# A change to a kernel

A Trainium2 kernel in raw Bass. Each change is traced through the code before it is run; then its result is given, and at the end why.

## The inputs

From the reference program:

~~~python
D_MODEL = 1024
BATCH = 1
SEQ = 512
DEPTH = 2
HEAD_DIM = 64
BLOCK = 128
A_HEADS = 8
A_KV = 2
WINDOW = 128
B_HEADS = 8
B_KV = 2
GRID_W = 64
C_WIDTH = 512
C_GROUPS = 4
C_GROUP_DIM = C_WIDTH // C_GROUPS
CHUNK = 128
N_BRANCH = 3
BRANCH_WIDTH = 512
ROPE_THETA = 10000.0
MEM_LEN = 256
X_HEADS = 4
X_HEAD_DIM = 128
X_WIDTH = X_HEADS * X_HEAD_DIM
D_FF = 2816
CONV_W = 3
ALPHA = (2 * DEPTH) ** 0.25
BETA = (8 * DEPTH) ** -0.25
LN_EPS = 1e-5
RMS_EPS = 1e-6
A_Q_W = A_HEADS * HEAD_DIM
A_KV_W = A_KV * HEAD_DIM
B_Q_W = B_HEADS * HEAD_DIM
B_KV_W = B_KV * HEAD_DIM
IN_SIZES = (A_Q_W, A_KV_W, A_KV_W, B_Q_W, B_KV_W, B_KV_W, 2 * C_WIDTH, N_BRANCH * D_MODEL)
D_IN = sum(IN_SIZES)
EPS = 1e-6
D_FF_2 = 4 * D_MODEL
N_EVEN = (DEPTH + 1) // 2
N_ODD = DEPTH // 2
BLOCK_Q = 128
REL_BUCKETS = 32
REL_MAX_DIST = 128
N_BIAS_HEADS = 8
SSD_D_INNER = D_MODEL
SSD_HEAD_DIM = 64
SSD_HEADS = SSD_D_INNER // SSD_HEAD_DIM
SSD_GROUPS = 4
SSD_STATE = 128
SSD_CONV = 4
RET_HEADS = 4
def setup_inputs(seed=0):
    out = dict(first_inputs(seed))
    for name, value in second_inputs(seed + 1).items():
        if name != "x":
            out[name + "_2"] = value
    return out
def setup_inputs(seed=0):
    import zlib
    import numpy as np
    out = dict(_drawn_inputs(seed))
    spreads = {}
    factors = {'b_gate': 4.392,
     'a_sink': 24.671,
     'b_q_gain': 8.0,
     'b_k_gain': 8.0,
     'c_ln_g': 8.0,
     'c_ln_b': 8.0,
     'c_bs': 8.0,
     'f_conv_b': 4.881,
     'e_conv_b_2': 5.837,
     'e_D_2': 16.477,
     'o_sinks_2': 8.0}
    for name, (base, spread) in spreads.items():
        noise = np.random.default_rng([zlib.crc32(name.encode()), seed]).standard_normal(out[name].shape)
        drawn = base * np.exp(spread * noise) if base else spread * noise
        out[name] = jnp.asarray(drawn.astype(out[name].dtype))
    for name, factor in factors.items():
        out[name] = (out[name] * factor).astype(out[name].dtype)
    return out
~~~

## The kernel

This version passes the check below. Parts that the changes do not touch are left out, as marked.

~~~python
from contextlib import ExitStack
import math
import numpy as np
import concourse.bass as bass
from concourse import mybir
ALU = mybir.AluOpType
ACT = mybir.ActivationFunctionType
AX = mybir.AxisListType.X
F32 = mybir.dt.float32
F32R = mybir.dt.float32r
ds = bass.ds
P = 128
S = 512
D = 1024
KD = D // P
NB = S // P
# ... lines 17 to 28 left out
HWIDE = 512
TT = 24
# ... lines 31 to 52 stand in the diff
    pos = np.arange(S, dtype=np.float32)
    f = np.float32
    def table(d, parts, where):
# ... lines 56 to 62 stand in the diff
    ropes += table(32, P, lambda p: row if p % 64 < 32 else col)
    ropes += table(128, P, lambda p: pos)
    ropes = np.stack(ropes, 1)
    band = np.zeros((P, 3 * P), np.float32)
    j = np.arange(3 * P)
    band[np.abs(i[:, None] - (j[None] - P)) > P] = NEG
    diag = np.where(i[None] >= i[:, None], 0.0, NEG).astype(np.float32)
    dist = 511 - np.arange(640)
    dpos = np.maximum(dist, 0)
    logd = np.log(np.maximum(dpos, 1).astype(f) / f(16)) / f(math.log(8.0)) * f(16)
    bucket = np.where(dpos < 16, dpos, np.minimum(16 + logd.astype(np.int32), 31))
    onehot = (np.arange(32)[:, None] == bucket[None]).astype(f)
    bmask = np.zeros((2, 8, 640), f)
    bmask[:, :, dist < 0] = NEG
    bmask[1, :, dist >= 128] = NEG
    lg = np.log(1.0 - 2.0 ** (-5.0 - np.arange(4)))
# ... lines 79 to 92 left out
def build(nc, a, out, bias_dram):
    ctx = ExitStack()
    with ctx:
# ... lines 96 to 103 left out
        T = sb("tiles", [P, TT, S])
        MAT = sb("mats", [P, len(CONSTS), P])
        M = {n: MAT[:, i, :] for i, n in enumerate(CONSTS)}
        T2 = sb("work", [P, 8, S])
        with nc.sbuf_tensor("split_tiles", [P, RT, S], F32R) as R:
            pass
        RF = sb("plain_tiles", [P, RT, S])
# ... lines 111 to 113 left out
        prm = sb("params", [P, 112])
# ... lines 115 to 118 left out
        G = ctx.enter_context(nc.psum_tensor("gemm", [P, 2, S], F32))
        Q = ctx.enter_context(nc.psum_tensor("scores", [P, 4, S], F32))
# ... lines 121 to 127 stand in the diff
            sem[f"w_landed{i}"] = s_
        class Engine:
            def __init__(self, kind, eng, waits):
                self.kind, self.eng = kind, eng
                self.ticks = {n: 0 for n in names}
                self.landed = [0] * WRING
                self.raw_free = [None] * WRING
                self.loads, self.units = 0, 0
                self.bank_freed = [None, None]
                self.params_in, self.tables_in, self.rows_in = {}, {}, {}
                self.x_ready, self.x_done = None, 0
                self.early, self.prepared = [], None
                self.sp, self.pool, self.act, self.dve, self.pe = (eng if kind == k else None for k in
                                                                   ("sp", "pool", "act", "dve", "pe"))
                self.seen = Seen([(n, 16 if "landed" in n or n == "out_stored" else 1) for n in waits])
            def tick(self, name, by=1):
                self.ticks[name] += by
                return self.ticks[name]
# ... lines 146 to 150 left out
        def issue_fetch(me, w, n, cols):
            s = me.loads % WRING
            me.loads += 1
            me.landed[s] += 16
# ... lines 155 to 159 left out
        def split_piece(me, s, landed, c0, n):
# ... lines 161 to 164 left out
            if me.pool:
                if c0 == 0:
                    me.pool.wait_ge(w_landed[s], landed)
# ... lines 168 to 174 left out
        def unit(me, w, K, src, bank, cols=P, N=S, ready=None, begin=True, end=True, between=None):
            s, landed = fetch(me, w, K * cols, cols)
# ... lines 177 to 187 left out
                            me.pe.wait_ge(sem["dve_step"], ready[k])
# ... lines 189 to 201 left out
        def prepare_pair(me, weights, K):
            raw = [fetch(me, w, K * P, P) for w in weights]
# ... lines 204 to 227 left out
                        me.pe.wait_ge(sem["dve_step"], ready[k])
# ... lines 229 to 238 left out
        def long_unit(me, w, K, src, bank, ready=None, between=None):
            first = WMAX
            unit(me, w[:, 0:first, :], first, src, bank, ready=ready, end=False, between=between)
            return unit(me, w[:, first:K, :], K - first, lambda k: src(first + k), bank,
                        ready=ready and ready[first:], begin=False)
# ... lines 244 to 247 left out
        def wcols(w, lead, k0, K, c0, cols=P):
            v = w if lead is None else w[ds(lead, 1)].rearrange("a r c -> (a r) c") if not isinstance(lead, int) \
# ... lines 250 to 254 left out
        def split_tiles(me, z, hi, lo):
# ... lines 256 to 260 left out
            if me.kind == "act":
                me.eng.wait_ge(sem["dve_to_act"], me.seen("dve_to_act"))
                me.eng.activation(hi, z, ACT.Copy).then_inc(sem["act_done"], 1)
                me.eng.wait_ge(sem["act_done"], me.seen("act_done"))
# ... lines 265 to 270 stand in the diff
            def calls():
# ... lines 272 to 280 left out
        def rstd(me, src, dst, scale, eps):
            if me.dve:
                me.dve.tensor_scalar(dst, src, scale, eps, ALU.mult, ALU.add).then_inc(sem["dve_done"], 1)
# ... lines 284 to 286 left out
            if me.act:
                me.act.wait_ge(sem["dve_to_act"], me.seen("dve_to_act"))
                me.act.activation(dst, dst, ACT.Sqrt).then_inc(sem["act_done"], 1)
                me.act.wait_ge(sem["act_done"], me.seen("act_done"))
                me.act.sem_inc(sem["act_to_dve"], 1)
            if me.dve:
                me.dve.reciprocal(dst, dst).then_inc(sem["dve_done"], 1)
                me.dve.wait_ge(sem["dve_done"], me.seen("dve_done"))
        def softmax(me, maps, nk, scale, bias, pm, sink=None, nmap=4):
# ... lines 296 to 336 left out
        def turn(me, pm, pt, nkb, nmap=4):
# ... lines 338 to 365 left out
        def mod_unit(me, l, i, free):
            which, piece, k = i // 24, i % 24 // KD, i % KD
            acc = O[:].rearrange("p t n -> p (t n)")
            s_, landed = fetch(me, a["mod_w_2"][l, which][k * P:(k + 1) * P, piece * D:(piece + 1) * D]
# ... lines 370 to 375 left out
                    me.dve.wait_ge(sem["dve_step"], free)
                    me.dve.wait_ge(sem["act_step"], me.mod_kept if i else me.c_ready)
                    me.dve.tensor_scalar(acc, W32[:, s_, :], c_act[:, 0:1], None, ALU.mult).then_inc(sem["dve_step"], 1)
                else:
                    me.dve.wait_ge(sem["dve_step"], me.mod_last)
                    me.dve.scalar_tensor_tensor(acc, W32[:, s_, :], c_act[:, k:k + 1], acc, ALU.mult,
                                                ALU.add).then_inc(sem["dve_step"], 1)
# ... lines 383 to 386 left out
                    me.act.wait_ge(sem["dve_step"], read)
                    if i >= KD:
                        me.act.wait_ge(sem["pe_step"], me.mod_summed)
                    me.act.activation(T2[:, 4:6, :], O[:], ACT.Copy).then_inc(sem["act_step"], 1)
# ... lines 391 to 395 left out
                me.pe.wait_ge(sem["act_step"], me.mod_kept)
                for t in range(8):
                    last = mm(me, Q[:, 0, t:t + 1], T2[:, 4 + t // 4, t % 4 * P:t % 4 * P + P], M["ones"][:, 0:1])
                last.then_inc(sem["pe_step"], 1)
            if me.dve:
                me.dve.wait_ge(sem["pe_step"], me.mod_summed)
                me.dve.tensor_copy(MD[:, n:n + 8], Q[:, 0, 0:8]).then_inc(sem["dve_step"], 1)
# ... lines 403 to 409 left out
                me.dve.wait_ge(sem["dve_step"], start - 1)
                me.dve.sem_inc(sem["dve_step"], 1)
            if me.act:
                me.act.wait_ge(sem["dve_step"], start)
# ... lines 414 to 446 left out
                        me.act.wait_ge(sem["dve_step"], mul[q - 2])
                    me.act.wait_ge(sem["unit_done"], done)
                    me.act.activation(acc, o, ACT.Identity, bias=c["f_conv_b"][:, tile:tile + 1],
                                      scale=kc[1]).then_inc(sem["act_step"], 1)
                left, right = me.tick("dve_step"), me.tick("dve_step")
                if me.dve:
                    me.dve.wait_ge(sem["act_step"], first)
                    me.dve.scalar_tensor_tensor(acc[:, 1:S], o[:, 0:S - 1], kc[0], acc[:, 1:S], ALU.mult,
                                                ALU.add).then_inc(sem["dve_step"], 1)
                    me.dve.wait_ge(sem["dve_step"], left)
                    me.dve.scalar_tensor_tensor(acc[:, 0:S - 1], o[:, 1:S], kc[2], acc[:, 0:S - 1], ALU.mult,
                                                ALU.add).then_inc(sem["dve_step"], 1)
# ... lines 459 to 465 left out
                    me.act.wait_ge(sem["dve_step"], ready[0])
                    me.act.activation(ga, ga, ACT.Gelu).then_inc(sem["act_step"], 1)
                mul[q] = me.tick("dve_step")
                if me.dve:
                    me.dve.wait_ge(sem["act_step"], gelu)
                    me.dve.wait_ge(sem["dve_step"], ready[1])
                    me.dve.tensor_tensor(h, ga, gb, ALU.mult).then_inc(sem["dve_step"], 1)
# ... lines 473 to 476 left out
                    me.act.wait_ge(sem["dve_step"], mul[q])
                    me.act.activation(hi, h, ACT.Copy).then_inc(sem["act_step"], 1)
                low[q] = me.tick("dve_step")
                if me.dve:
                    me.dve.wait_ge(sem["act_step"], high[q])
                    me.dve.tensor_tensor(lo, h, hi.bitcast(F32), ALU.subtract).then_inc(sem["dve_step"], 1)
# ... lines 483 to 507 left out
                        me.dve.wait_ge(sem["act_step"], me.x_done)
                        me.dve.scalar_tensor_tensor(X[:, j, :], X[:, j, :], scale, G[:, j % 2, :], ALU.mult,
                                                    ALU.add).then_inc(sem["dve_step"], 1)
# ... lines 511 to 527 left out
                me.dve.wait_ge(sem["pe_step"], me.part_mean)
                me.dve.wait_ge(sem["dve_step"], after)
                me.dve.tensor_tensor(X[:, j, :], X[:, j, :], O[:, 0, :], ALU.subtract).then_inc(sem["dve_step"], 1)
            me.square_made[j] = me.tick("act_step")
            if me.act:
                me.act.wait_ge(sem["dve_step"], moved)
                me.act.activation(norm_square(j), X[:, j, :], ACT.Square).then_inc(sem["act_step"], 1)
# ... lines 535 to 542 left out
                        me.dve.wait_ge(sem["dve_step"], added)
                        me.dve.tensor_tensor(total if j == first - 1 else O[:, 0, :],
                                             X[:, 0, :] if j == 1 else O[:, 0, :],
                                             X[:, j, :], ALU.add).then_inc(sem["dve_step"], 1)
# ... lines 547 to 549 left out
                        me.dve.wait_ge(sem["dve_step"], summed)
                        me.dve.tensor_scalar(total, total, KD / first, None, ALU.mult).then_inc(sem["dve_step"], 1)
# ... lines 552 to 556 left out
                    me.dve.wait_ge(sem["dve_step"], moved)
                    me.dve.tensor_tensor(total, X[:, first, :] if j == first + 1 else total,
                                         X[:, j, :], ALU.add).then_inc(sem["dve_step"], 1)
# ... lines 560 to 562 left out
                me.pe.wait_ge(sem["dve_step"], me.part_total)
                mm(me, O[:, 0, :], M["mean"], T[:, 13, :]).then_inc(sem["pe_step"], 1)
# ... lines 565 to 572 left out
                    me.pe.wait_ge(sem["act_step"], me.square_made[j])
# ... lines 574 to 579 left out
                    done.then_inc(sem["pe_step"], 1)
# ... lines 581 to 586 left out
                    me.act.wait_ge(sem["pe_step"], me.squares_read[j - 4])
                me.act.activation(sq, tile, ACT.Square).then_inc(sem["act_step"], 1)
# ... lines 589 to 594 left out
                    me.pe.wait_ge(sem["act_step"], me.squares_made[i])
# ... lines 596 to 598 left out
                    last.then_inc(sem["pe_step"], 1)
        def centred_norm(me, g, b, first, fills, hand_over=False):
# ... lines 601 to 605 left out
                me.pe.wait_ge(sem["dve_step"], me.rest_total)
                for q in range(4):
                    last = mm(me, Q[32 * q:32 * q + 32, 2, 0:P], M["mean"][:, 0:32], total[:, q * P:(q + 1) * P])
                last.then_inc(sem["pe_step"], 1)
            if me.act:
                me.act.wait_ge(sem["pe_step"], shift)
                me.act.activation(s_, Q[:, 2, 0:P], ACT.Square).then_inc(sem["act_step"], 1)
# ... lines 613 to 615 left out
                mm(me, Q[:, 3, :], M["mean"], total).then_inc(sem["pe_step"], 1)
# ... lines 617 to 619 left out
                me.dve.wait_ge(sem["act_step"], squared)
                me.dve.wait_ge(sem["pe_step"], me.squares_summed)
                me.dve.scalar_tensor_tensor(s_, O[:, 1, 0:P], 1e-5, s_, ALU.add,
                                            ALU.subtract).then_inc(sem["dve_step"], 1)
            if me.act:
                me.act.wait_ge(sem["dve_step"], spread_var)
                me.act.activation(s_, s_, ACT.Sqrt, scale=1024.0).then_inc(sem["act_step"], 1)
            if me.dve:
                me.dve.wait_ge(sem["act_step"], root)
                me.dve.reciprocal(s_, s_).then_inc(sem["dve_step"], 1)
# ... lines 630 to 634 left out
                        me.dve.wait_ge(sem["pe_step"], centre)
                    me.dve.tensor_tensor(X[:, j, :], X[:, j, :], Q[:, 3, :], ALU.subtract).then_inc(sem["dve_step"], 1)
# ... lines 637 to 975 left out
        def second_tables(me):
# ... lines 977 to 1005 left out
            scaled, moved = me.tick("dve_step"), me.tick("dve_step")
# ... lines 1007 to 1021 left out
        def modulation(me, last):
            four = MD[:].rearrange("p (s c) -> p s c", c=24)
            gains = PB[:, 185:249].rearrange("p (s c) -> p s c", c=16)
            moved, pre, post = me.tick("dve_step"), me.tick("dve_step"), me.tick("dve_step")
# ... lines 1026 to 1045 left out
        def pre_norm(me, s_):
# ... lines 1047 to 1053 left out
            scaled, high = {}, {}
# ... lines 1055 to 1072 left out
        def post_norm(me, s_, then, following=None):
# ... lines 1074 to 1079 left out
            scaled, added = {}, {}
# ... lines 1081 to 1113 left out
        def mixer(me, l):
            c = PRM[l]
            zi = lambda n: wcols(a["w_in"], l, 0, KD, n * P)
            Aq, Ak, Av = T[:, 0:4, :], T[:, 4:6, :], T[:, 6, :].rearrange("p (c f) -> p c f", c=NB)
            Bq, Bk, Bv = T[:, 9:13, :], T[:, 13:15, :], T[:, 15, :].rearrange("p (c f) -> p c f", c=NB)
# ... lines 1119 to 1125 left out
            if l == 0:
                layer_columns(me, 0)
                me.c_ready = me.tick("act_step")
                if me.act:
                    me.act.wait_ge(sem["c_landed"], 32)
                    me.act.activation(c_act, c_act, ACT.Silu).then_inc(sem["act_step"], 1)
                if me.pe:
                    me.pe.wait_ge(sem["mats_landed"], 16)
            fresh = me.tick("dve_step")
            if me.dve:
                me.dve.wait_ge(sem["params"], me.rows_in[l])
                me.dve.wait_ge(sem["dve_step"], me.params_in[l])
                me.dve.wait_ge(sem["tables"], me.tables_in[l])
# ... lines 1139 to 1141 left out
            def gelu_unit(n, dst, bank, done=None):
                done = done or unit(me, zi(n), KD, xs, bank)
                made = me.tick("act_step")
                if me.act:
                    me.act.wait_ge(sem["unit_done"], done)
                    me.act.activation(dst, G[:, bank, :], ACT.Gelu).then_inc(sem["act_step"], 1)
                me.bank_freed[bank] = ("act_step", made)
                return made
            def rope_in(bank, done, dst, cos, sin, tmp, gain, after):
                turned, kept = me.tick("dve_step"), me.tick("dve_step")
# ... lines 1152 to 1158 stand in the diff
                    else:
                        me.dve.scalar_tensor_tensor(tmp, G[:, bank, :], gain, sin, ALU.mult,
                                                    ALU.mult).then_inc(sem["dve_step"], 1)
                        me.dve.scalar_tensor_tensor(dst, G[:, bank, :], gain, cos, ALU.mult,
# ... lines 1163 to 1182 stand in the diff
                   for j in range(4)]
            parts, turned_at, made_q = {}, {}, {}
            def a_unit(i):
# ... lines 1186 to 1194 stand in the diff
                me.pe.wait_ge(sem["act_step"], g_v[3])
                for j in range(4):
                    last = mm(me, O[:, 0, :], M["mean"], V[:, j, :], j == 0, j == 3)
# ... lines 1198 to 1204 left out
            for j in range(4):
                moved = me.tick("dve_step")
# ... lines 1207 to 1210 left out
                if me.act:
                    me.act.wait_ge(sem["dve_step"], moved)
# ... lines 1213 to 1215 left out
            w_turned, w_kept = me.tick("pe_step"), me.tick("act_step")
            if me.pe:
                me.pe.wait_ge(sem["tables"], me.tables_in[l])
# ... lines 1219 to 1221 left out
            if me.act:
                me.act.wait_ge(sem["pe_step"], w_turned)
                me.act.activation(wsT, Q[:, 0, :], ACT.Copy).then_inc(sem["act_step"], 1)
# ... lines 1225 to 1247 left out
            affine = []
            for j in range(4):
                scaled = me.tick("dve_step")
                if me.dve:
                    me.dve.tensor_tensor(V[:, j, :], V[:, j, :], T[:, 23, :], ALU.mult).then_inc(sem["dve_step"], 1)
                affine.append(me.tick("act_step"))
                if me.act:
                    me.act.wait_ge(sem["dve_step"], scaled)
                    me.act.activation(V[:, j, :], V[:, j, :], ACT.Identity, bias=c["c_ln_b"][:, j:j + 1],
                                      scale=c["c_ln_g"][:, j:j + 1]).then_inc(sem["act_step"], 1)
# ... lines 1258 to 1261 left out
            if me.act:
                me.act.wait_ge(sem["unit_done"], done)
                me.act.activation(T2[:, 3, :], G[:, 1, :], ACT.Copy).then_inc(sem["act_step"], 1)
# ... lines 1265 to 1284 stand in the diff
            vn_made = []
# ... lines 1286 to 1292 stand in the diff
                vn_made.append(me.tick("act_step"))
                if me.act:
                    me.act.wait_ge(sem["pe_step"], turned)
                    me.act.activation(T2[:, 4 + g, :], Q[:, g, :], ACT.Copy).then_inc(sem["act_step"], 1)
# ... lines 1297 to 1313 left out
            def c_gated(g):
# ... lines 1315 to 1320 left out
                if me.act:
                    me.act.wait_ge(sem["dve_step"], gated)
                    me.act.activation(R[:, 8 + g, :], V[:, g, :], ACT.Copy).then_inc(sem["act_step"], 1)
# ... lines 1324 to 1334 left out
            scored, turned, kept, valued, split, biased_at, made_exp, diag_made = {}, {}, {}, {}, {}, {}, {}, {}
            b_ready = {}
# ... lines 1337 to 1341 left out
            def scores(s):
                blk, pr, g, kb, nkb = place(s)
                qt, kd = (Aq, Ak) if s < 16 else (Bq, Bk)
# ... lines 1345 to 1358 stand in the diff
                                  kd[64 * m:64 * m + 64, g, kb * P:(kb + nkb) * P])
                    last.then_inc(sem["pe_step"], 1)
            def peak(s):
# ... lines 1362 to 1384 left out
                if me.act:
                    me.act.wait_ge(sem["dve_step"], steps[-1])
                    for m in range(2):
# ... lines 1388 to 1390 left out
                        else:
                            me.act.activation(probs[:, m, :], logits[:, m, :], ACT.Exp, bias=nm[:, m:m + 1],
                                              scale=rq[:, blk, 2 * pr + m:2 * pr + m + 1],
# ... lines 1394 to 1453 left out
            pending, o1_free, bparts, gates = {}, {"dve": 0}, {}, {}
# ... lines 1455 to 1476 left out
            def gate_in(n, d, s, bank):
                raw = me.tick("dve_step")
# ... lines 1479 to 1504 left out
            def finish(s):
# ... lines 1506 to 1514 left out
                elif s == 1:
                    b_ready["vraw"] = me.tick("act_step")
                    if me.act:
                        me.act.wait_ge(sem["unit_done"], pending[s])
                        me.act.activation(T[:, 19, :], G[:, 1, :], ACT.Copy).then_inc(sem["act_step"], 1)
                    me.bank_freed[1] = ("act_step", b_ready["vraw"])
                elif s < 6:
                    i, bank = s - 2, s % 2
                    squared = me.tick("act_step")
                    if me.act:
                        me.act.wait_ge(sem["unit_done"], pending[s])
                        if i >= 2:
                            me.act.wait_ge(sem["pe_step"], bparts["stat", i - 2])
# ... lines 1528 to 1531 left out
                    bparts[i] = rope_in(bank, pending[s], Bq[:, i, :], cosB, sinB, T[:, 23, :], c["gains"][:, 0:1],
                                        bparts["rot"])
                elif s < 14:
                    gate_in(2, s - 6, s, s % 2)
                elif s < 18:
                    for h in range(2):
                        branch_in(2, 2 * (s - 14) + h, pending[s][h], h)
                elif s < 26:
                    gate_in(0, s - 18, s, s % 2)
                elif s < 30:
                    for h in range(2):
                        branch_in(0, 2 * (s - 26) + h, pending[s][h], h)
                elif s < 38:
# ... lines 1545 to 1555 stand in the diff
                        me.pe.wait_ge(sem["dve_step"], split[s - 1])
                        for b in range(NB):
                            last = mm(me, O[:, 0, 256 + 8 * b + 2 * i:258 + 8 * b + 2 * i],
                                      T[:, 16 + i % 2, b * P:(b + 1) * P], M["pair"][:, 0:P:64])
                        last.then_inc(sem["pe_step"], 1)
                    if i == 3:
                        eps, root, rec, scaled = (me.tick("dve_step"), me.tick("act_step"), me.tick("dve_step"),
                                                  me.tick("dve_step"))
                        flat = st[:, 16:48]
                        if me.dve:
                            me.dve.wait_ge(sem["pe_step"], bparts["stat", i])
                            me.dve.tensor_scalar(flat, O[:, 0, 256:288], 1.0, 1e-6, ALU.mult,
                                                 ALU.add).then_inc(sem["dve_step"], 1)
                        if me.act:
                            me.act.wait_ge(sem["dve_step"], eps)
                            me.act.activation(flat, flat, ACT.Sqrt).then_inc(sem["act_step"], 1)
                        if me.dve:
                            me.dve.wait_ge(sem["act_step"], root)
# ... lines 1574 to 1580 stand in the diff
                    if me.pe:
                        me.pe.wait_ge(sem["dve_step"], b_ready["k1"])
                        me.pe.wait_ge(sem["act_step"], b_ready["sqk"])
                        mm(me, O[:, 1, :], M["pair"], T[:, 18, :]).then_inc(sem["pe_step"], 1)
# ... lines 1585 to 1588 left out
                    if me.act:
                        me.act.wait_ge(sem["dve_step"], eps)
                        me.act.activation(T[:, 18, :], T[:, 18, :], ACT.Sqrt).then_inc(sem["act_step"], 1)
                    o1_free["dve"] = eps
                    b_ready["rootk"] = root
                elif s == 2:
                    rec, scaled = me.tick("dve_step"), me.tick("dve_step")
                    if me.dve:
                        me.dve.wait_ge(sem["act_step"], b_ready["rootk"])
                        me.dve.reciprocal(T[:, 18, :], T[:, 18, :]).then_inc(sem["dve_step"], 1)
# ... lines 1599 to 1619 stand in the diff
                    if me.act:
                        me.act.wait_ge(sem["pe_step"], flipped)
                        me.act.activation(T[:, 15, :], O[:, 1, :], ACT.Copy).then_inc(sem["act_step"], 1)
                    b_ready["v"] = v_made
# ... lines 1624 to 1691 left out
        def mlp(me, layer, tables=None):
# ... lines 1693 to 1725 left out
            def down(first, last):
                split_at = [low[q] for q in range(first, last)]
                for j in range(KD):
                    make = unit if last - first <= KD else long_unit
                    done = make(me, w2[first * P:last * P, j * P:(j + 1) * P].rearrange("(k p) n -> p k n", p=P),
                                last - first, lambda k: ring(first + k), j % 2,
                                ready=split_at if j == 0 else None)
# ... lines 1733 to 1755 left out
        def even(me):
# ... lines 1757 to 1982 left out
            def outputs(p):
                read[p] = me.tick("pe_step")
                if me.pe:
                    me.pe.wait_ge(sem["dve_step"], mults[p, 1])
                    for cs in range(NB):
                        for hh in range(2):
                            E = ebuf[p % 2][:, 1280 * hh:1280 * hh + 1280]
# ... lines 1990 to 2254 left out
            def empty(s):
                for kind, n, done, bank in pend[s]:
# ... lines 2257 to 2260 left out
                    else:
                        landed[kind, n] = plain_in({"q": qt, "k": kt}[kind](n), done, bank,
                                                           scale=0.125 if kind == "q" else 1.0)
            def ssd_scale(part):
# ... lines 2265 to 2286 left out
                if part in (2, 3, 4):
                    for p in range(*((0, 2), (2, 5), (5, 8))[part - 2]):
                        scaled, high, low = me.tick("dve_step"), me.tick("act_step"), me.tick("dve_step")
# ... lines 2290 to 2357 left out
        def odd(me):
# ... lines 2359 to 2362 left out
            cos, sin, turn_tmp = T[:, 6, :], T[:, 7, :], T[:, 19, :]
# ... lines 2364 to 2372 left out
            def home(h, n):
                if n >= 4 and h in (1, 2):
                    return T[:, {1: 14, 2: 4}[h] + n - 4, :]
                return homes[h][0][:, homes[h][1][n], :]
# ... lines 2377 to 2382 left out
            def kept_as(dst, done, bank, func=ACT.Copy, scale=1.0, after=None):
                made = me.tick("act_step")
                if me.act:
                    if after is not None:
                        me.act.wait_ge(sem[after[0]], after[1])
                    me.act.wait_ge(sem["unit_done"], done)
                    me.act.activation(dst, G[:, bank, :], func, scale=scale).then_inc(sem["act_step"], 1)
# ... lines 2390 to 2393 left out
                me.dve.tensor_scalar(nsink, sinks, -1.0, None, ALU.mult).then_inc(sem["dve_step"], 1)
# ... lines 2395 to 2413 stand in the diff
            UNITS = [("s", 2), ("s", 3)] + [(0, n) for n in range(6)] + [(1, n) for n in range(6)] + [(2, 0), (2, 1)]
# ... lines 2415 to 2418 left out
            def scores(s):
                blk, pr, g, kb, nkb = place(s)
                nk = nkb * P
                scored[s] = me.tick("pe_step")
# ... lines 2423 to 2428 stand in the diff
                        last = mm(me, Q[:, 2 * (s % 2) + m, 0:nk],
# ... lines 2430 to 2432 left out
            def peak(s):
# ... lines 2434 to 2447 left out
                if me.act:
                    me.act.wait_ge(sem["dve_step"], peaked[s])
                    if s >= 2:
                        me.act.wait_ge(sem["pe_step"], turned[s - 2])
# ... lines 2452 to 2469 left out
            def turn_over(s):
# ... lines 2471 to 2479 left out
                if me.act:
                    me.act.wait_ge(sem["pe_step"], turned[s])
                    if s >= 2:
                        me.act.wait_ge(sem["pe_step"], valued[s - 2])
                    me.act.activation(pt(s)[:, :, 0:nkb * P], Q[:, 2 * (s % 2):2 * (s % 2) + 2, 0:nkb * P],
                                      ACT.Copy).then_inc(sem["act_step"], 1)
            def values(s):
# ... lines 2487 to 2489 left out
                if me.pe:
                    me.pe.wait_ge(sem["act_step"], kept[s])
# ... lines 2492 to 2500 left out
                if me.act:
                    me.act.wait_ge(sem["pe_step"], valued[s])
                    me.act.activation(hi, o, ACT.Copy).then_inc(sem["act_step"], 1)
                if me.dve:
# ... lines 2505 to 2511 stand in the diff
                    if me.dve:
# ... lines 2513 to 2523 stand in the diff
                    made[h, n] = kept_as(home(h, n), done, bank, ACT.Silu)
            def turn_in(h, n):
# ... lines 2526 to 2551 stand in the diff
                        me.act.activation(home(h, n), bank, ACT.Copy).then_inc(sem["act_step"], 1)
                    side["free"] = ("act_step", made[h, n])
            for s in range(17):
                if s >= 1:
                    kind, n, done, bank = pend[s - 1]
                    if kind == "s":
                        q_made.append(kept_as(qs(n), done, bank, scale=0.125))
# ... lines 2559 to 2573 left out
                if s == 2:
                    decayed = me.tick("tables", 16)
                    if me.sp:
                        me.sp.wait_ge(sem["dve_step"], me.x_ready[-1])
                        me.sp.dma_start(T2[:, 4:8, :], a["decay"].rearrange("h p n -> p h n")).then_inc(sem["tables"], 16)
# ... lines 2579 to 2624 left out
            def retain_root(h):
                summed, moved, root, rec = (me.tick("pe_step"), me.tick("dve_step"), me.tick("act_step"),
# ... lines 2627 to 2866 left out
~~~

## The check

Each version is built for the chip and then run in the instruction-level simulator with its race detector on. The run must end, and the outputs must be finite and agree with the reference within bounds. A version can fail by a data race, a semaphore race, a deadlock, NaN or inf, wrong values, a read of memory that it has not written, or a refusal by the build. The simulator fills memory that was never written with NaN and refuses most reads of bytes that still belong to an earlier tile. The race detector takes semaphore waits and drains, with what follows from them, as order. Queue order serves between TensorE's matmuls and transposes, except in the row-tile case below; on another engine it does not order a compute instruction's write after an earlier compute instruction's read, whatever the distance. It also counts as data races, when nothing orders them, two engines on one PSUM bank and 32-partition quadrant, reads included; two matmuls from different row tiles of one tiling mode into one bank and quadrant; and two Pool instructions in which different Q7 cores both read or both write the same 16 partitions, the cores being counted from each operand's start partition. A wait on an engine's compute instruction covers its earlier compute instructions. Most reads of SBUF or PSUM bytes last written under another tensor's name are refused, padding included.

## Change 1, to the kernel above

~~~diff
--- before.py
+++ after.py
@@ -31,22 +31,12 @@
 AHEAD = 3
 RT = 24
 LAM_INIT = 0.8 - 0.6 * math.exp(0.0)
-CONSTS = ["ident", "ones", "mean", "pair", "rotA", "rotB", "rotC", "dup0", "dup1", "tri", "flip",
+CONSTS = ["ident", "ones", "mean", "pair", "tri", "flip",
           "row0", "row1", "row2", "row3"]
 def constants():
     i = np.arange(P)
     c = {"ident": np.eye(P), "ones": np.ones((P, P)), "mean": np.full((P, P), 1.0 / D),
          "pair": (i[:, None] // 64 == i[None] // 64) / 64.0, "tri": (i[:, None] <= i[None]) * 1.0, "flip": np.eye(P)[::-1]}
-    for name, half in (("rotA", 32), ("rotB", 16), ("rotC", 64)):
-        m = np.zeros((P, P))
-        for o in range(P):
-            if o % (2 * half) < half:
-                m[o + half, o] = -1.0
-            else:
-                m[o - half, o] = 1.0
-        c[name] = m
-    for g in range(2):
-        c[f"dup{g}"] = (i[:, None] == 64 * g + i[None] % 64) * 1.0
     for q in range(4):
         c[f"row{q}"] = np.repeat((i // 32 == q)[:, None] * 1.0, P, 1)
     mats = np.stack([c[n] for n in CONSTS], 1).astype(np.float32)
@@ -56,7 +46,8 @@
         half = d // 2
         inv = f(10000.0) ** (-np.arange(half, dtype=np.float32) * f(2.0 / d))
         ang = np.stack([where(p) * inv[p % d % half] for p in range(parts)]).astype(np.float32)
-        return np.cos(ang).astype(f), np.sin(ang).astype(f)
+        sign = np.where(np.arange(parts) % d < half, 1.0, -1.0).astype(f)
+        return np.cos(ang).astype(f), np.sin(ang).astype(f) * sign[:, None]
     row, col = np.floor(pos / 64).astype(f), (pos % 64).astype(f)
     ropes = []
     ropes += table(64, P, lambda p: pos)
@@ -121,7 +112,8 @@
         O = ctx.enter_context(nc.psum_tensor("outs", [P, 2, S], F32))
         names = ["w_read", "w_split", "w_rounded", "unit_done", "bank_free", "pe_to_dve", "dve_to_pe", "dve_to_act", "act_to_dve",
                  "act_to_pe", "dve_done", "act_done", "pool_done", "in_landed", "dve_to_sp", "out_stored",
-                 "dve_to_pool", "dve_step", "act_step", "pe_step", "params", "tables", "bias_stored", "hankel", "x_landed0", "x_landed1", "pool_step", "mats_landed", "ident_landed", "c_landed"]
+                 "dve_to_pool", "dve_step", "act_step", "pe_step", "params", "tables", "bias_stored", "hankel", "x_landed0", "x_landed1", "pool_step", "mats_landed", "ident_landed", "c_landed", "turn_landed",
+                 "keys_landed"]
         sem = {n: ctx.enter_context(nc.semaphore(n)) for n in names}
         w_landed = [ctx.enter_context(nc.semaphore(f"w_landed{i}")) for i in range(WRING)]
         for i, s_ in enumerate(w_landed):
@@ -265,6 +257,21 @@
                 me.eng.sem_inc(sem["act_to_dve"], 1)
         def mm(me, o, l, r, start=True, stop=True):
             return me.eng.matmul(o, l, r, start=start, stop=stop)
+        def turn_by_dma(me, dst, src, half):
+            landed = me.tick("turn_landed", 16 * (P // half))
+            if me.act:
+                for p0 in range(0, P, 2 * half):
+                    for to, come in ((p0, p0 + half), (p0 + half, p0)):
+                        me.act.dma_start(dst[to:to + half], src[come:come + half]).then_inc(sem["turn_landed"], 16)
+            return landed
+        def double_by_dma(me, dst, src):
+            landed = me.tick("keys_landed", 64)
+            if me.act:
+                for g in range(2):
+                    for m in range(2):
+                        me.act.dma_start(dst[64 * m:64 * m + 64, g, :],
+                                         src[64 * g:64 * g + 64, :]).then_inc(sem["keys_landed"], 16)
+            return landed
         def bc(ap, n):
             return ap.unsqueeze(1).broadcast_to([ap.shape[0], n, ap.shape[1]])
         def total(me, z, o, const, n):
@@ -1152,7 +1159,7 @@
                 if me.dve:
                     me.dve.wait_ge(sem["unit_done"], done)
                     if after is not None:
-                        me.dve.wait_ge(sem["pe_step"], after)
+                        me.dve.wait_ge(sem["turn_landed"], after)
                     if gain is None:
                         me.dve.tensor_tensor(tmp, G[:, bank, :], sin, ALU.mult).then_inc(sem["dve_step"], 1)
                         me.dve.tensor_tensor(dst, G[:, bank, :], cos, ALU.mult).then_inc(sem["dve_step"], 1)
@@ -1163,20 +1170,17 @@
                                                     ALU.mult).then_inc(sem["dve_step"], 1)
                 me.bank_freed[bank] = ("dve_step", kept)
                 return turned, kept
-            def rope_turn(rot, parts, dst, tmp, free, copied=None):
-                turned, kept = parts
-                ready = me.tick("pe_step")
-                if me.pe:
-                    me.pe.wait_ge(sem["dve_step"], max(turned, free))
-                    if copied is not None:
-                        me.pe.wait_ge(sem["act_step"], copied)
-                    mm(me, O[:, 1, :], M[rot], tmp).then_inc(sem["pe_step"], 1)
+            def rope_out(half, parts, tmp, moved, free):
+                if me.act:
+                    me.act.wait_ge(sem["dve_step"], max(parts[0], free))
+                return turn_by_dma(me, moved, tmp, half)
+            def rope_turn(parts, dst, moved, landed):
                 made = me.tick("dve_step")
                 if me.dve:
-                    me.dve.wait_ge(sem["dve_step"], kept)
-                    me.dve.wait_ge(sem["pe_step"], ready)
-                    me.dve.tensor_tensor(dst, dst, O[:, 1, :], ALU.add).then_inc(sem["dve_step"], 1)
-                return ready, made
+                    me.dve.wait_ge(sem["dve_step"], parts[1])
+                    me.dve.wait_ge(sem["turn_landed"], landed)
+                    me.dve.tensor_tensor(dst, dst, moved, ALU.add).then_inc(sem["dve_step"], 1)
+                return made
             if me.pe:
                 me.pe.wait_ge(sem["dve_step"], fresh)
             g_v = [gelu_unit(16 + j, V[:, j, :], j % 2, first_two[j] if first_two and j < 2 else None)
@@ -1186,9 +1190,10 @@
                 done = unit(me, zi(i), KD, xs, i % 2)
                 dst = Aq[:, i, :] if i < 4 else T2[:, 2, :]
                 parts[i] = rope_in(i % 2, done, dst, cosA, sinA, T2[:, i % 2, :], None, turned_at.get(i - 2))
+                turned_at[i] = rope_out(32, parts[i], T2[:, i % 2, :], T[:, 11 + i % 2, :], made_q.get(i - 2, 0))
             def a_turn(i):
                 dst = Aq[:, i, :] if i < 4 else T2[:, 2, :]
-                turned_at[i], made_q[i] = rope_turn("rotA", parts[i], dst, T2[:, i % 2, :], made_q.get(i - 1, 0))
+                made_q[i] = rope_turn(parts[i], dst, T[:, 11 + i % 2, :], turned_at[i])
             a_unit(0)
             total_v = me.tick("pe_step")
             if me.pe:
@@ -1265,20 +1270,17 @@
             me.bank_freed[1] = ("act_step", av_raw)
             a_turn(4)
             g_u = [gelu_unit(12, U[:, 0, :], 0)]
-            dup_a, av_t = me.tick("pe_step"), me.tick("pe_step")
+            if me.act:
+                me.act.wait_ge(sem["dve_step"], made_q[4])
+            ak_landed = double_by_dma(me, Ak, T2[:, 2, :])
+            av_t = me.tick("pe_step")
             if me.pe:
-                me.pe.wait_ge(sem["dve_step"], made_q[4])
-                for g in range(2):
-                    last = mm(me, Q[:, 2 + g, :], M[f"dup{g}"], T2[:, 2, :])
-                last.then_inc(sem["pe_step"], 1)
                 me.pe.wait_ge(sem["act_step"], av_raw)
                 for b in range(NB):
                     last = me.pe.transpose(Q[:, 1, b * P:(b + 1) * P], T2[:, 3, b * P:(b + 1) * P], M["ident"])
                 last.then_inc(sem["pe_step"], 1)
-            ak_made, av_made = me.tick("act_step"), me.tick("act_step")
+            av_made = me.tick("act_step")
             if me.act:
-                me.act.wait_ge(sem["pe_step"], dup_a)
-                me.act.activation(Ak, Q[:, 2:4, :], ACT.Copy).then_inc(sem["act_step"], 1)
                 me.act.wait_ge(sem["pe_step"], av_t)
                 me.act.activation(T[:, 6, :], Q[:, 1, :], ACT.Copy).then_inc(sem["act_step"], 1)
             g_u.append(gelu_unit(13, U[:, 1, :], 1))
@@ -1286,7 +1288,7 @@
             for g in range(4):
                 turned = me.tick("pe_step")
                 if me.pe:
-                    me.pe.wait_ge(sem["act_step"], max(affine[g], (w_kept, av_made, ak_made, ak_made)[g]))
+                    me.pe.wait_ge(sem["act_step"], max(affine[g], (w_kept, av_made, 0, 0)[g]))
                     for b in range(NB):
                         last = me.pe.transpose(Q[:, g, b * P:(b + 1) * P], V[:, g, b * P:(b + 1) * P], M["ident"])
                     last.then_inc(sem["pe_step"], 1)
@@ -1345,14 +1347,15 @@
                 scored[s] = me.tick("pe_step")
                 if me.pe:
                     if s == 0:
-                        me.pe.wait_ge(sem["act_step"], ak_made)
+                        me.pe.wait_ge(sem["keys_landed"], ak_landed)
+                        me.pe.wait_ge(sem["dve_step"], made_q[4])
                     if s < 2:
                         me.pe.wait_ge(sem["dve_step"], q_free[2 * s + 1])
                     else:
                         me.pe.wait_ge(sem["act_step"], kept[s - 2])
                     if s == 16:
-                        me.pe.wait_ge(sem["dve_step"], b_ready["q"])
-                        me.pe.wait_ge(sem["act_step"], b_ready["k"])
+                        me.pe.wait_ge(sem["dve_step"], max(b_ready["q"], b_ready["scale"]))
+                        me.pe.wait_ge(sem["keys_landed"], b_ready["k"])
                     for m in range(2):
                         last = mm(me, Q[:, 2 * (s % 2) + m, 0:nkb * P],
                                   qt[64 * m:64 * m + 64, pr, blk * P:(blk + 1) * P],
@@ -1545,11 +1548,15 @@
                     gate_in(1, s - 30, s, s % 2)
             def before_unit(s):
                 if s == 0:
-                    bparts["rot"], b_ready["k1"] = rope_turn("rotB", bparts["k"], T[:, 22, :], T[:, 23, :], 0)
-                elif 2 <= s < 6:
+                    bparts["rot"] = rope_out(16, bparts["k"], T[:, 23, :], T[:, 8, :], 0)
+                elif s == 1:
+                    b_ready["k1"] = rope_turn(bparts["k"], T[:, 22, :], T[:, 8, :], bparts["rot"])
+                elif 3 <= s < 7:
+                    i = s - 3
+                    b_ready["q"] = rope_turn(bparts[i], Bq[:, i, :], T[:, 7 + i % 2, :], bparts["rot"])
+                if 2 <= s < 6:
                     i = s - 2
-                    bparts["rot"], b_ready["q"] = rope_turn("rotB", bparts[i], Bq[:, i, :], T[:, 23, :],
-                                                            o1_free["dve"], b_ready.get("k"))
+                    bparts["rot"] = rope_out(16, bparts[i], T[:, 23, :], T[:, 7 + i % 2, :], b_ready["k1"])
                     bparts["stat", i] = me.tick("pe_step")
                     if me.pe:
                         me.pe.wait_ge(sem["act_step"], bparts["sq", i])
@@ -1574,7 +1581,7 @@
                             me.dve.reciprocal(flat, flat).then_inc(sem["dve_step"], 1)
                             me.dve.wait_ge(sem["dve_step"], rec)
                             me.dve.tensor_scalar(flat, flat, 0.125, None, ALU.mult).then_inc(sem["dve_step"], 1)
-                        b_ready["q"], b_ready["eps"] = scaled, eps
+                        b_ready["scale"], b_ready["eps"] = scaled, eps
             def after_unit(s):
                 if s == 1:
                     sums, eps, root = me.tick("pe_step"), me.tick("dve_step"), me.tick("act_step")
@@ -1599,21 +1606,15 @@
                         me.dve.wait_ge(sem["dve_step"], rec)
                         me.dve.tensor_tensor(T[:, 22, :], T[:, 22, :], T[:, 18, :], ALU.mult).then_inc(sem["dve_step"], 1)
                     b_ready["k2"] = scaled
-                elif s in (3, 4):
-                    g = s - 3
-                    doubled, kd = me.tick("pe_step"), me.tick("act_step")
-                    if me.pe:
-                        me.pe.wait_ge(sem["dve_step"], max(b_ready["k2"], b_ready["q"]))
-                        mm(me, O[:, 1, :], M[f"dup{g}"], T[:, 22, :]).then_inc(sem["pe_step"], 1)
+                elif s == 3:
                     if me.act:
-                        me.act.wait_ge(sem["pe_step"], doubled)
-                        me.act.activation(Bk[:, g, :], O[:, 1, :], ACT.Copy).then_inc(sem["act_step"], 1)
-                    b_ready["k"] = kd
+                        me.act.wait_ge(sem["dve_step"], b_ready["k2"])
+                    b_ready["k"] = double_by_dma(me, Bk, T[:, 22, :])
                 elif s == 7:
                     flipped, v_made = me.tick("pe_step"), me.tick("act_step")
                     if me.pe:
-                        me.pe.wait_ge(sem["dve_step"], b_ready["q"])
-                        me.pe.wait_ge(sem["act_step"], max(b_ready["vraw"], b_ready["k"]))
+                        me.pe.wait_ge(sem["dve_step"], o1_free["dve"])
+                        me.pe.wait_ge(sem["act_step"], b_ready["vraw"])
                         for b in range(NB):
                             last = me.pe.transpose(O[:, 1, b * P:(b + 1) * P], T[:, 19, b * P:(b + 1) * P], M["ident"])
                         last.then_inc(sem["pe_step"], 1)
@@ -2395,19 +2396,16 @@
             first_two = unit_pair(me, odd_pair(), KD, xs, me.x_ready)
             raw = [kept_as(T[:, 4 + i, :], first_two[i], i) for i in range(2)]
             q_made = [kept_as(qs(pr), *next_unit(3 * D + pr * P), scale=0.125) for pr in range(2)]
-            doubled, natural, k_made, v_made = (me.tick("pe_step"), me.tick("pe_step"), me.tick("act_step"),
-                                                me.tick("act_step"))
+            natural, v_made = me.tick("pe_step"), me.tick("act_step")
+            if me.act:
+                me.act.wait_ge(sem["act_step"], raw[0])
+            doubled = double_by_dma(me, T[:, 16:18, :], T[:, 4, :])
             if me.pe:
                 me.pe.wait_ge(sem["act_step"], raw[1])
-                for g in range(2):
-                    last = mm(me, Q[:, 2 + g, :], M[f"dup{g}"], T[:, 4, :])
-                last.then_inc(sem["pe_step"], 1)
                 for b in range(NB):
                     last = me.pe.transpose(Q[:, 1, b * P:(b + 1) * P], T[:, 5, b * P:(b + 1) * P], M["ident"])
                 last.then_inc(sem["pe_step"], 1)
             if me.act:
-                me.act.wait_ge(sem["pe_step"], doubled)
-                me.act.activation(T[:, 16:18, :], Q[:, 2:4, :], ACT.Copy).then_inc(sem["act_step"], 1)
                 me.act.wait_ge(sem["pe_step"], natural)
                 me.act.activation(T[:, 18, :], Q[:, 1, :], ACT.Copy).then_inc(sem["act_step"], 1)
             scored, peaked, exped, scaled, turned, kept, valued, split, pend = ({} for _ in range(9))
@@ -2423,6 +2421,7 @@
                 if me.pe:
                     me.pe.wait_ge(sem["act_step"], max(q_made[pr], v_made, kept.get(s - 2, 0)))
                     me.pe.wait_ge(sem["hankel"], me.hankels)
+                    me.pe.wait_ge(sem["keys_landed"], doubled)
                     for m in range(2):
                         mm(me, Q[:, 2 * (s % 2) + m, 0:nk], M["flip"], bias(2 * pr + m)[:, 256 - nk:256], True, False)
                     for m in range(2):
@@ -2505,7 +2504,8 @@
                     me.dve.wait_ge(sem["act_step"], high)
                     me.dve.tensor_tensor(lo, o, hi.bitcast(F32), ALU.subtract).then_inc(sem["dve_step"], 1)
             landed, made = {}, {}
-            side = {"bank": O[:, 1, :], "free": None, "tmp": None}
+            side = {"bank": O[:, 1, :], "free": None, "tmp": None, "added": 0}
+            moved_tile = lambda h: (RF[:, 4, :], RF[:, 4, :], RF[:, 6, :], T2[:, 3, :])[h]
             def take_in(h, n, done, bank):
                 if n < 2:
                     spun, plain = me.tick("dve_step"), me.tick("dve_step")
@@ -2513,11 +2513,14 @@
                         me.dve.wait_ge(sem["unit_done"], done)
                         me.dve.wait_ge(sem["tables"], me.angles)
                         if side["tmp"] is not None:
-                            me.dve.wait_ge(sem["pe_step"], side["tmp"])
+                            me.dve.wait_ge(sem["turn_landed"], side["tmp"])
                         me.dve.tensor_tensor(turn_tmp, G[:, bank, :], sin, ALU.mult).then_inc(sem["dve_step"], 1)
                         me.dve.tensor_tensor(home(h, n), G[:, bank, :], cos, ALU.mult).then_inc(sem["dve_step"], 1)
                     me.bank_freed[bank] = ("dve_step", plain)
                     landed[h, n] = plain
+                    if me.act:
+                        me.act.wait_ge(sem["dve_step"], max(spun, side["added"]))
+                    side["tmp"] = turn_by_dma(me, moved_tile(h), turn_tmp, 64)
                 elif n < 4:
                     landed[h, n] = kept_as(home(h, n), done, bank)
                 else:
@@ -2526,26 +2529,23 @@
                 if n >= 4:
                     return
                 bank, free = side["bank"], side["free"]
+                if n < 2:
+                    made[h, n] = side["added"] = me.tick("dve_step")
+                    if me.dve:
+                        me.dve.wait_ge(sem["dve_step"], landed[h, n])
+                        me.dve.wait_ge(sem["turn_landed"], side["tmp"])
+                        me.dve.tensor_tensor(home(h, n), home(h, n), moved_tile(h), ALU.add).then_inc(sem["dve_step"], 1)
+                    return
                 spun = me.tick("pe_step")
                 if me.pe:
                     if free is not None:
                         me.pe.wait_ge(sem[free[0]], free[1])
-                    me.pe.wait_ge(sem["dve_step" if n < 2 else "act_step"], landed[h, n])
-                    if n < 2:
-                        mm(me, bank, M["rotC"], turn_tmp).then_inc(sem["pe_step"], 1)
-                    else:
-                        for b in range(NB):
-                            last = me.pe.transpose(bank[:, b * P:(b + 1) * P], home(h, n)[:, b * P:(b + 1) * P],
-                                                   M["ident"])
-                        last.then_inc(sem["pe_step"], 1)
-                if n < 2:
-                    side["tmp"] = spun
-                    made[h, n] = me.tick("dve_step")
-                    if me.dve:
-                        me.dve.wait_ge(sem["pe_step"], spun)
-                        me.dve.tensor_tensor(home(h, n), home(h, n), bank, ALU.add).then_inc(sem["dve_step"], 1)
-                    side["free"] = ("dve_step", made[h, n])
-                else:
+                    me.pe.wait_ge(sem["act_step"], landed[h, n])
+                    for b in range(NB):
+                        last = me.pe.transpose(bank[:, b * P:(b + 1) * P], home(h, n)[:, b * P:(b + 1) * P],
+                                               M["ident"])
+                    last.then_inc(sem["pe_step"], 1)
+                if True:
                     made[h, n] = me.tick("act_step")
                     if me.act:
                         me.act.wait_ge(sem["pe_step"], spun)
~~~

### Trace

1. The diff, hunk by hunk.
 - `CONSTS` loses rotA/rotB/rotC/dup0/dup1, so `MAT` shrinks by five tiles.
 - `table` folds a sign into the sine rows.
 - Two semaphores are added, `turn_landed` and `keys_landed`.
 - `turn_by_dma` and `double_by_dma` are added; both issue DMAs from ACT.
 - `rope_in` waits on `turn_landed` instead of `pe_step`.
 - `rope_turn` is split into `rope_out` (DMA into `moved`) and an add on DVE from SBUF.
 - `a_unit`/`a_turn` use `T[:, 11 + i % 2, :]` as landing tiles.
 - Ak is doubled by DMA; the Q[:, 2:4] matmuls and the copy go, and with them the `ak_made` waits.
 - `scores` waits on `keys_landed`, `made_q[4]` and `b_ready["scale"]`.
 - `before_unit`/`after_unit` move the B ropes to T[:, 7] and T[:, 8], one step later, and double Bk by DMA.
 - `odd` doubles its keys into T[:, 16:18] by DMA.
 - `take_in`/`turn_in` in `odd` turn through `moved_tile(h)`.

2. The sign. rotA had `m[o + half, o] = -1` for the low half, so out[o] = -tmp[o+half], where tmp = G*sin. Now tmp[o+half] carries sin*(-1) and is moved to o, giving -G*sin. For the high half, out[o] = tmp[o-half] with sign +1. The swap in `turn_by_dma` sends p0+half to p0 and p0 to p0+half. The two agree for half = 32, 16 and 64. In B the table is `table(32, P, ...)`, d = 32, half 16, as used. The gain multiplies before the turn, as before. Values hold.

3. Counts. `16 * (P // half)`: half 32 gives 64, and the loops give p0 = 0, 64 with two DMAs each, 4*16 = 64. Half 16 gives 128; p0 = 0, 32, 64, 96, eight DMAs, 128. Half 64 gives 32; two DMAs. `double_by_dma` makes four DMAs, 64. No wait is unreachable, and ACT is a legal HWDGE issuer. The copies are fp32 to fp32 in SBUF with the partition in dim 0.

4. Key doubling. dup_g put source row 64g + (i%64) at row i. The DMA writes dst[64m:64m+64, g] from src[64g:64g+64]; same result. For Ak, ACT first waits `made_q[4]`, the last write of T2[:, 2, :]. `scores(0)` waits `keys_landed` >= 64 in the first layer. For Bk, ACT waits `b_ready["k2"]`, and `scores(16)` waits the next total. Could the second batch help meet the first wait? The B batch is issued at `after_unit(3)`, and ACT's exponentials of the early score steps stand on PE's scores, though that interleaving is left out. Within one batch the wait is for the full total of everything issued, so no subset can meet it.

5. The A rope, first trips. `a_unit(0)`: DVE writes T2[:, 0, :]; ACT runs `me.act.wait_ge(sem["dve_step"], max(parts[0], free))` with free = `made_q.get(-2, 0)` = 0, then issues four DMAs into T[:, 11, :]. `turned_at[0]` = 64, counting from this batch. `a_unit(1)`: `rope_in` gets `turned_at.get(-1)` = None, so DVE waits no landing; it writes T2[:, 1, :]. ACT waits `parts[1][0]` and `made_q.get(-1, 0)` = 0, then issues four DMAs into T[:, 12, :], with total 128.
 Question: is batch 0 known to have landed before batch 1 is issued? `rope_in` and `rope_out` for i = 1 contain no wait on 64. Only `a_turn(0)`, if DVE runs it before `a_unit(1)`'s writes, would supply one.

6. The order of those calls. The calls of `a_unit` for units 1 to 4 are left out. The printed code points one way: two temporaries `T2[:, i % 2, :]`, two landing tiles, the lookups `turned_at.get(i - 2)` and `made_q.get(i - 2, 0)`, and `a_turn(4)` placed only after the A value unit. That is a pipeline in which the turn lags its unit by one: `a_unit(i)`, then `a_turn(i-1)`. With a turn before the next unit, the alternating pair would have no use.

7. The consequence, under that order. DVE's `a_turn(0)` runs `me.dve.wait_ge(sem["turn_landed"], landed)` with 64 while batches 0 and 1 may both be in flight: eight DMAs, each giving 16, on one semaphore. The Trainium skill's DMA page states that completion is not FIFO per issuing engine, and that two DMAs in flight sharing one semaphore let the later one's engine completions fill the count. So 64 can be met with, say, three DMAs of batch 0 and one of batch 1, and the add `dst + moved` then reads rows of T[:, 11, :] that have not landed. Under the old code PE order made this count safe, since PE's matmuls complete in order.

8. Middle and last trips. `rope_out(2)` waits `made_q[0]` and `parts[2]`; the former covers batch 0, but batch 1 has no landing wait before it, since `rope_in(2)` waits `turned_at[0]`. So `a_turn(1)`, waiting 128, has batch 2 beside it. `rope_out(4)` waits `made_q[2]`; batch 3 may still be in flight when `a_turn(3)` waits 256. `a_turn(4)` waits 320 and closes the last batch. The same exposure recurs at i = 1 to 4.

9. The B rope against the same question. `rope_out` of k is at s = 0; its turn at s = 1 waits the total. For i = 0, `rope_in` has `after = bparts["rot"]`, so DVE has waited for the k batch before `parts[0]`, and ACT waits `max(parts[0][0], b_ready["k1"])`. For i = 1, DVE waits batch 0's total in `rope_in` because there is only one tmp, T[:, 23, :]. Each batch is fenced before the next. `before_unit(3..6)` turns i = 0..3 with `bparts["rot"]` still naming batch i, since the turn precedes the new `rope_out`. The landing tile T[:, 7 + i % 2, :] for i = 2 was read by the i = 0 add at s = 3; ACT at s = 4 waits `parts[2][0]`, whose DVE program place comes after that add if `finish` follows. The statistics scale `b_ready["scale"]` is still awaited at s = 16.

10. `odd`. `take_in` waits `side["tmp"]` before rewriting `turn_tmp`, so each batch of 32 is fenced, and `side["added"]` protects the landing tile. After `turn_in` has waited the last total nothing is outstanding. Keys: ACT waits `raw[0]`, the copy into T[:, 4, :], and PE waits `keys_landed`. Whether RF tiles 4 and 6 and T2[:, 3, :] are free there rests on left-out lines.

11. Removed waits. (w_kept, av_made, 0, 0) for Q[:, 2:4]: the old reader of those banks is gone too, and `affine[g]` remains. In O[:, 1, :], the s == 7 transpose now waits `o1_free["dve"]`, DVE's read of the key sums; the rope and doubling users of that bank are removed. Both close.

12. Weighing. The sign, counts, key doubling, B and odd paths hold on the printed lines. The A path's double buffering keeps two ACT batches on `turn_landed` at once, with intermediate waits at 64, 128 and so on that either batch's increments can meet. This is met first, in the first layer. It depends on the lagged call order, which is inferred, and on the detector not taking same-queue DMA as ordered. The forecast is a semaphore race; the unordered read of T[:, 11, :] is its second face.

Verdict before the run: it fails with a semaphore race (chance of passing: 33 in 100).

### Result

The version failed with a semaphore race.

~~~text
SemaphoreRace: Activation (I-6517) increments semaphore 130:turn_landed from 64 to 80 and is not ordered after DVE (I-9963)'s wait for it >= 64, which can be met by Activation (I-6504) (incremented it to 16), Activation (I-6505) (incremented it to 32), Activation (I-6506) (incremented it to 48), Activation (I-6507) (incremented it to 64) and also by Activation (I-6505) (incremented it to 32), Activation (I-6506) (incremented it to 48), Activation (I-6507) (incremented it to 64) and this update: on hardware the wait may pass after either.
~~~

## Trying a fix

Step 7 found this: DVE (I-9963) is the wait for 64, Activation I-6504 to I-6507 are batch 0, and I-6517, 64 to 80, opens batch 1. Each batch needs the previous total awaited on ACT; both helpers get that wait, as `keys_landed` has the same form.

~~~diff
--- before.py
+++ after.py
@@ -261,4 +261,6 @@
             landed = me.tick("turn_landed", 16 * (P // half))
             if me.act:
+                if landed > 16 * (P // half):
+                    me.act.wait_ge(sem["turn_landed"], landed - 16 * (P // half))
                 for p0 in range(0, P, 2 * half):
                     for to, come in ((p0, p0 + half), (p0 + half, p0)):
@@ -268,4 +270,6 @@
             landed = me.tick("keys_landed", 64)
             if me.act:
+                if landed > 64:
+                    me.act.wait_ge(sem["keys_landed"], landed - 64)
                 for g in range(2):
                     for m in range(2):
~~~

Every increment of a batch is now ordered after all increments that earlier waits counted, so no intermediate total can be met by a later batch. ACT waits only for DMAs it has already issued, which adds no cycle. The remaining risk is a hidden data race: the source `T[:, 22, :]` or a landing tile may be reused in left-out lines without a wait on the DMA. Chance of passing: 60 in 100.

The patched version passed the check.

The pass confirms that waiting on ACT for the previous total removes the race; the patched version was not run on a chip. The patch cures the fault but adds more order than needed: the two A batches no longer fly together. "Each batch needs the previous total awaited on ACT" is too strong: by the rule a semaphore per landing tile would also serve, since batch i is issued only after `made_q[i - 2]`. No run tested the `keys_landed` hunk alone, so its need is not proven.

## Why change 1 failed

The deciding rule is in the message: different sets of increments must not be able to meet one wait. An increment that the wait did not count is safe when it is ordered after the wait, or after the increments that the wait counted. Before the change each turn was one PE matmul with one increment of `pe_step`, and in-order completion gave the second kind of order. On a chip the add could read rows of `T[:, 11, :]` not yet landed.

The trace in hindsight. Steps 5 and 7 decided it; step 7's "three DMAs of batch 0 and one of batch 1" is the message's second set.

Step 8 is false in "The same exposure recurs at i = 1 to 4". The A waits with a later batch beside them are 64, 128, 192 and 256, the turns 0 to 3, so it recurs at 1 to 3. `a_turn(4)` waits for 320, the whole A total, as step 8 itself says.

Step 6 guessed the left-out call order. The failing run supports it: with `a_turn(0)` ahead of `a_unit(1)`, `parts[1]` would follow the wait. Step 4's score interleaving, step 9's place of `finish` and step 10's free tiles rest on left-out lines. The pass of the patched version shows no fault there, but does not settle the order of those lines.

To carry over. When a hand-over is moved from in-order matmuls to DMAs, check for each intermediate wait that the next batch on the same semaphore is issued only after that wait or after the DMAs it counts have landed; batches that are to stay in flight together and are waited for one at a time need a semaphore each.
